# A change to a kernel

A Trainium2 kernel in raw Bass. Each change is traced through the code before it is run; then its result is given, and at the end why.

## The inputs

From the reference program:

~~~python
D_MODEL = 2048
BATCH = 1
SEQ = 256
DEPTH = 2
CHUNK = 64
N_META = 16
ROPE_THETA = 500000.0
NORM_EPS = 1e-5
N_A_LAYERS = DEPTH // 2
N_B_LAYERS = DEPTH - N_A_LAYERS
A_HEADS = 8
A_HEAD_DIM = D_MODEL // (2 * A_HEADS)
A_ROT = A_HEAD_DIM // 4
A_QBLOCK = 128
B_HEAD_DIM = 64
B_Q_HEADS = D_MODEL // B_HEAD_DIM
B_KV_HEADS = 4
B_GROUP = B_Q_HEADS // B_KV_HEADS
B_ROT = B_HEAD_DIM // 4
WINDOW = 128
WINDOW_CHUNKS = WINDOW // CHUNK
DEPTH_2 = 1
Q_BLOCK = 128
SB_HEAD_DIM = 128
SB_WIDTH = D_MODEL // 4
SB_HEADS = SB_WIDTH // SB_HEAD_DIM
FOX_HEAD_DIM = 128
FOX_WIDTH = D_MODEL // 4
FOX_HEADS = FOX_WIDTH // FOX_HEAD_DIM
RWKV_HEAD_DIM = 64
RWKV_WIDTH = D_MODEL // 2
RWKV_HEADS = RWKV_WIDTH // RWKV_HEAD_DIM
DECAY_LORA = 64
AAA_LORA = 64
GATE_LORA = 160
RWKV_IN = 3 * RWKV_WIDTH + DECAY_LORA + AAA_LORA + GATE_LORA
N_BRANCHES = 3
N_IN = 3 * SB_WIDTH + 3 * FOX_WIDTH + FOX_HEADS + RWKV_IN + N_BRANCHES * D_MODEL
D_FF = 4 * D_MODEL
RMS_EPS = 1e-6
def setup_inputs(seed=0):
    out = dict(first_inputs(seed))
    for name, value in second_inputs(seed + 1).items():
        if name != "x":
            out[name + "_2"] = value
    return out
def setup_inputs(seed=0):
    import zlib
    import numpy as np
    out = dict(_drawn_inputs(seed))
    spreads = {}
    factors = {'a_lambda_k2': 3.162,
     'a_subln': 4.431,
     'kv_norm': 8.0,
     'b_norm': 8.0,
     'b_sinks': 8.0,
     'rwkv_k_k_2': 51.884,
     'rwkv_ln_w_2': 2.737,
     'rwkv_ln_b_2': 25.241}
    for name, (base, spread) in spreads.items():
        noise = np.random.default_rng([zlib.crc32(name.encode()), seed]).standard_normal(out[name].shape)
        drawn = base * np.exp(spread * noise) if base else spread * noise
        out[name] = jnp.asarray(drawn.astype(out[name].dtype))
    for name, factor in factors.items():
        out[name] = (out[name] * factor).astype(out[name].dtype)
    return out
~~~

## The kernel

This version passes the check below. Parts that the changes do not touch are left out, as marked.

~~~python
from contextlib import ExitStack
import concourse.bass as bass
import numpy as np
from concourse import mybir
ALU = mybir.AluOpType
ACT = mybir.ActivationFunctionType
F32 = mybir.dt.float32
F32R = mybir.dt.float32r
AX = mybir.AxisListType
D = 2048
SEQ = 256
META = 16
NT = SEQ + META
KT = D // 128
CHUNK = 64
# ... lines 16 to 36 left out
    at, n = {}, 0
    for name, size in sizes:
        at[name] = (n, n + size)
# ... lines 40 to 45 left out
LEVELS = (1, 2, 4, 8, 16, 32)
# ... lines 47 to 53 left out
        self.sem, self.per = sem, len(names)
# ... lines 55 to 57 left out
    def step(self, name):
        self.now += 1
        if self.at_[name] != self.now:
            raise ValueError(f"step {name} out of order, at {self.now}")
        self.now %= self.per
        return 1
    def at(self, name, i=0):
        return self.at_[name] + self.per * i
# ... lines 66 to 77 left out
def build(nc, w, x, params, consts, lora, rows, out, spill):
    with ExitStack() as ctx:
# ... lines 80 to 103 left out
        ps = ctx.enter_context(nc.psum_tensor("ps", [128, 8, 512], F32))
        def c(name, rows=128):
            a, b = C_AT[name]
            return C[0:rows, a:b]
# ... lines 108 to 142 left out
        def tile(pe, phase_name, t, i, per, parts, n, m=128, ready=None, late=()):
# ... lines 144 to 269 left out
        def mm(o, lhsT, rhs, start=True, stop=True):
            return nc.tensor.matmul(o, lhsT, rhs, start=start, stop=stop)
# ... lines 272 to 649 left out
        def start_dve(dve):
# ... lines 651 to 671 left out
            for s in range(4):
                h = slice(8 * (s % 2), 8 * (s % 2) + 8)
                dve.wait_ge(hi_done, s // 2 + 1)
                nc.vector.tensor_tensor(wl[:, s // 2, h, :], raw[:, s, :, :], wh[:, s // 2, h, :].bitcast(F32),
                                        ALU.subtract)\
# ... lines 677 to 713 left out
        def attn_a_sum(pe, i):
            T, V = SA["t"], SA["v"]
            pe.wait_ge(V.sem, V.at("sqs", i))
            mm(ps[:, 2, 0:NT], c("ones"), fa["sqo"][:, 0, :])\
                .then_inc(T.sem, T.step("osum"))
        def attn_a_pe(pe):
# ... lines 720 to 724 left out
            for i in range(HEADS_A):
# ... lines 726 to 763 left out
                for d in range(2):
                    o = ps[:, 6 + d, :]
                    f = slice(128 * d, 128 * d + 128)
                    for n, (v_, w_) in enumerate(((0, 0), (0, 1), (1, 0))):
                        mm(o[:, 0:NT], vs[v_][0:META, 2, f], wms[w_][0:META, :], start=(n == 0), stop=False)
                    for at, tok in ((256, 0), (0, 1)):
                        for v_, w_ in ((0, 0), (0, 1), (1, 0)):
                            ins = mm(o[:, 0:256], vs[v_][:, tok, f], wts[w_][:, at:at + 256], start=False,
# ... lines 772 to 777 left out
        def attn_a_scores(pe, i, lower, upper):
# ... lines 779 to 796 left out
            for tok in range(2):
                for d in range(2):
                    nc.tensor.transpose(ps[:, 2, 256 * tok + 128 * d:256 * tok + 128 * d + 128],
                                        fa["vT"][:, d, 128 * tok:128 * tok + 128], c("ident"))
            for d in range(2):
                ins = nc.tensor.transpose(ps[0:META, 3, 128 * d:128 * d + 128], fa["vT"][:, d, 256:NT], c("ident"))
            ins\
                .then_inc(T.sem, T.step("vt"))
        def attn_a_act(act):
            A, T, V = SA["a"], SA["t"], SA["v"]
            for i in range(HEADS_A):
# ... lines 808 to 824 left out
                for d in range(2):
# ... lines 826 to 828 left out
                    nc.scalar.activation(fa["vT"][:, d, :], ps[:, d, 0:NT], ACT.Copy)\
# ... lines 830 to 877 left out
        def attn_a_dve(dve):
# ... lines 879 to 918 left out
            for i in range(HEADS_A):
# ... lines 920 to 934 left out
                for tok, rows in enumerate((128, 128, META)):
                    src = ps[0:rows, 2 + tok // 2, 256 * (tok % 2):256 * (tok % 2) + 256]
                    dve.wait_ge(A.sem, A.at("vh2" if tok == 2 else "vh1", i))
                    nc.vector.scalar_tensor_tensor(
                        out=vs[1][0:rows, tok, :], in0=src, scalar=st[0:rows, A_COL + tok:A_COL + tok + 1],
                        in1=vs[0][0:rows, tok, :].bitcast(F32), op0=ALU.mult, op1=ALU.subtract)\
# ... lines 941 to 964 left out
                nc.vector.tensor_tensor(wms[1][0:META, :], ps[0:META, 3, 0:NT], wms[0][0:META, :].bitcast(F32), ALU.subtract)\
                    .then_inc(V.sem, V.step("wTml"))
                dve.wait_ge(A.sem, A.at("wT", i))
                nc.vector.tensor_tensor(wts[1][:, 128:512], ps[:, 2, 0:384], wts[0][:, 128:512].bitcast(F32), ALU.subtract)\
# ... lines 969 to 1004 left out
        YB = phase("gain_b", a="y0 y1 y2 y3")["a"]
# ... lines 1006 to 1101 left out
        def turn_kv(pe):
            pe.wait_ge(SK["v"].sem, SK["v"].at("v3"))
            kv = f2["kv"]
            for b in range(5):
                keys = slice(64 * b - 64, 64 * b) if b else slice(NT - 64, NT)
                for k in range(2):
                    for a in range(2):
                        at = 256 * (b % 2) + 128 * k
                        ins = mm(ps[64 * a:64 * a + 64, 4 + b // 2, at:at + 128], kv[:, 2 + k, keys], c("ident"))
            ins\
                .then_inc(SK["t"].sem, SK["t"].step("vt"))
        def attn_b_pe(pe):
# ... lines 1114 to 1116 left out
            def quad(o, lhsT, rhs, start=True, stop=True):
                return nc.tensor.matmul(o, lhsT, rhs, start=start, stop=stop, skip_group_check=True)
# ... lines 1119 to 1122 left out
            for s in range(STEPS_B):
# ... lines 1124 to 1127 left out
                halves = [(slice(64 * a, 64 * a + 64), 2 + a) for a in range(2)]
                for rows, at, keys, to in ((slice(0, 64), 0, slice(0, 80), 48), (slice(64, 128), 64, slice(0, 144), 48),
# ... lines 1130 to 1132 left out
                    for r_, b in halves:
                        ins = quad(ps[rows, b, to + keys.start:to + keys.stop], q[r_, s % 2, at:at + 64],
# ... lines 1135 to 1170 left out
                for b, cols, w_ in ((0, slice(0, 256), w2[:, 256:512]), (1, slice(0, 256), wx[:, 0:256]),
                                    (2, slice(0, 256), wx[:, 256:512]), (3, slice(128, 256), w2[:, 0:128]),
                                    (4, slice(128, 256), w2[:, 128:256])):
                    for a in range(2):
                        r_ = slice(64 * a, 64 * a + 64)
                        ins = quad(o[r_, cols], v2[r_, b, 64 * g:64 * g + 64], w_[r_, :], start=(b == 0),
# ... lines 1177 to 1217 left out
        def attn_b_dve(dve):
# ... lines 1219 to 1240 left out
            flat = ps[:, 4:7, :].rearrange("p a b -> p (a b)")
            nc.vector.tensor_copy(f2["v2"].rearrange("p a b -> p (a b)"), flat[:, 0:1280])\
# ... lines 1243 to 1292 left out
        two = TwoNorms("two", ("fin", "mix_pre"), SEQ, b_out.blocks(),
                       carve([("pairs", 2 * PAIR), ("sq", 2, 2 * SEQ), ("sum", 2 * SEQ), ("gain", KT), ("col", 4), ("rs", SEQ)]))
        NCH = SEQ // CHUNK
# ... lines 1296 to 1298 left out
        SS = phase("rw_small", a="tanh sig0 sig1", v=" ".join(f"d{k} n{k} m{k}" for k in range(3)))
        fr = carve([("pair_y", KT * SEQ), ("gc", 6, 256), ("aq", 8, 128), ("bx", 8, 64), ("cx", 8, 64), ("LT", 8, 64),
                    ("BQ", 8, 64), ("CA", 8, 64), ("CQ", 8, 64), ("X", 8, 64), ("Y", 8, 64), ("bT", 8, 64),
                    ("cT", 8, 64), ("vT", 8, 64), ("gab", 4, 256), ("tab", 4, 256), ("a", 2, 256), ("ec", 2, 256),
                    ("enc", 2, 256), ("t1", 2, 256), ("g", 2, 256), ("bon", 2, 256), ("S", 128), ("R", 128), ("U", 128),
# ... lines 1304 to 1308 left out
        gab, tab, om = fr["gab"], fr["tab"], fr["om"]
        tmp = {n: og[:, 2 * k:2 * k + 2, 0:256] for k, n in enumerate("r k v kk".split())}
        tmp.update({n: fr[n] for n in "a ec enc t1 g bon".split()})
        zs = C[:, C_AT["cos_a"][0]:C_AT["cos_a"][0] + 1024].rearrange("p (a b) -> p a b", a=4)
        H4 = range(4)
        ST = phase("attn_z",
                   a="va abs exp ln relu zm0 zm1 zm2 ew ya fabs fexp fln frelu " + " ".join(f"x{k}" for k in range(8)) + " vb yb",
                   t="z logw ya f wt yb",
                   v="sq_a l m0 m1 fb ya fl ncum fm0 fm1 fm2 sq_b mx0 mx1 nb rr " + " ".join(f"n{k}" for k in range(8)) + " wt yb")
# ... lines 1318 to 1326 left out
        def zz_pe(pe):
            A, T, V = ST["a"], ST["t"], ST["v"]
            L, W, pr, vv = fz["p"], fz["q"], fz["p"], fz["vv"]
            def value_tile(t, between=None):
                k = VALUES.index(t) % 4
                if t == 8:
                    pe.wait_ge(two.V.sem, two.V.at(f"x{KT - 1}"))
                if t == 23:
                    pe.wait_ge(V.sem, V.at("ya"))
                token_tile(pe, FIRST["zz"] + t, 0, k, (ps[:, 4, :], ps[:, 5, :]), hh, hl, between=between)\
                    .then_inc(tile_done, 1)
            def dense(ts):
                for t in ts:
# ... lines 1340 to 1348 left out
                    elif t >= 2:
                        pe.wait_ge(two.V.sem, two.V.at(f"z{t - 2}"))
                    acc = ps[:, 6 + t % 2, :]
                    if t == 3:
                        opening(pe, "zz", acc, hh, hl, SEQ, Quarters(two.V, "l_"), t).then_inc(tile_done, 1)
                    elif t < 3:
                        for k in range(6):
                            if t == 0 and k in (0, 3):
                                pe.wait_ge(two.V.sem, two.V.at("l11" if k == 0 else "l15"))
                            if t == 0 and k == 4:
                                two.pe_sum(pe)
                            if t == 1 and k == 1:
                                two.pe_all(pe)
# ... lines 1362 to 1367 left out
            def weigh(k, step):
                for h in H4:
                    o = ps[:, 4 + h // 2, 256 * (h % 2):256 * (h % 2) + 256]
                    mm(o, vv[:, 4 * k + h, 0:128], W[:, h, 0:256], stop=False)
                    ins = mm(o[:, 128:256], vv[:, 4 * k + h, 128:256], W[:, h, 256:384], start=False)
# ... lines 1373 to 1376 left out
            for h in H4:
                mm(ps[:, h, 0:256], zk_a[:, h, 0:128], zq_a[:, h, :])
# ... lines 1379 to 1384 left out
            for h in H4:
# ... lines 1386 to 1388 left out
                on_mask(o[:, 128:256], c("ones"), L[:, h, 256:384])
# ... lines 1390 to 1395 left out
            weigh(0, "ya")
# ... lines 1397 to 1422 left out
            weigh(1, "yb")
            dense(range(30, 33))
        def zz_act(act):
# ... lines 1426 to 1429 left out
            def land(ts):
                for t in ts:
# ... lines 1432 to 1443 left out
                    else:
# ... lines 1445 to 1447 left out
                        nc.scalar.activation(tmp["rkv"[q]][:, p_, :], acc, ACT.Copy, scale=om[:, p_, q:q + 1])\
                            .then_inc(SZ.sem, SZ.step(f"z{t}"))
            two.act_root(act)
            act.dma_start(fr["lw"], lora[:, 0:2, :]).then_inc(lora_in, 16)
            land(range(0, 1))
            two.act_pair(act, 0)
            two.act_pair(act, 1)
            land(range(1, 2))
            two.act_pair(act, 2)
            two.act_pair(act, 3)
            land(range(2, 9))
            act.wait_ge(two.V.sem, two.V.at(f"x{KT - 1}"))
# ... lines 1460 to 1478 left out
            mask = c("not_after").unsqueeze(1).to_broadcast([128, 4, 128])
            for k in range(3):
                nc.scalar.activation(ps[:, 0:4, 128 * k:128 * k + 128], mask, ACT.Copy, scale=0.0 if k == 1 else 1.0)\
# ... lines 1482 to 1488 left out
            act.wait_ge(T.sem, T.at("ya"))
            nc.scalar.activation(yh[:, 0:4, :], ybank, ACT.Copy)\
                .then_inc(A.sem, A.step("ya"))
# ... lines 1492 to 1504 left out
            S = SS["a"]
            act.wait_ge(SS["v"].sem, SS["v"].at("m0"))
            nc.scalar.activation(zs[0:64, 0, :], zs[0:64, 0, :], ACT.Tanh)\
                .then_inc(S.sem, S.step("tanh"))
            act.wait_ge(SS["v"].sem, SS["v"].at("m2"))
            nc.scalar.activation(zs[:, 1, :], zs[:, 1, :], ACT.Sigmoid)\
                .then_inc(S.sem, S.step("sig0"))
            nc.scalar.activation(zs[32:64, 2, :], zs[32:64, 2, :], ACT.Sigmoid)\
                .then_inc(S.sem, S.step("sig1"))
# ... lines 1514 to 1526 left out
            act.wait_ge(T.sem, T.at("yb"))
            nc.scalar.activation(yh[:, 4:8, :], ybank, ACT.Copy)\
                .then_inc(A.sem, A.step("yb"))
            land(range(30, 33))
        def zz_dve(dve):
            A, T, V, Q = ST["a"], ST["t"], ST["v"], SS["v"]
            flat = "p a b -> p (a b)"
# ... lines 1534 to 1536 left out
            dve.wait_ge(two.V.sem, two.V.at("z2"))
# ... lines 1538 to 1540 left out
            nc.vector.scalar_tensor_tensor(out=L.rearrange(flat), in0=fz["q"].rearrange(flat), scalar=-1.0,
                                                  in1=u.rearrange(flat), op0=ALU.mult, op1=ALU.subtract)\
# ... lines 1543 to 1552 left out
            for k, (name, j, rows, t) in enumerate((("mu_wa", 0, slice(0, 128), 12), ("mu_g", 0, slice(0, 128), 14),
# ... lines 1554 to 1558 left out
                nc.vector.tensor_tensor(old[rows, 1:256], x_[:, 0:255], x_[:, 1:256], ALU.subtract)\
# ... lines 1560 to 1569 left out
            dve.wait_ge(A.sem, A.at("ya"))
            nc.vector.tensor_tensor(yl[:, 0:4, :], ybank, yh[:, 0:4, :].bitcast(F32), ALU.subtract)\
                .then_inc(V.sem, V.step("ya"))
# ... lines 1573 to 1576 left out
            nc.vector.tensor_tensor_scan(f[0:4, 0, :], c("ones", 4)[:, 0:1].to_broadcast([4, 256]),
                                                f[0:4, 1, :], 0.0, ALU.mult, ALU.add)\
                .then_inc(V.sem, V.step("ncum"))
            mask = c("future").unsqueeze(1).to_broadcast([128, 4, 128])
            dve.wait_ge(A.sem, A.at("ew"))
            for k in range(2):
                nc.vector.tensor_copy(ps[:, 0:4, 256 * k:256 * k + 128], mask)\
# ... lines 1584 to 1610 left out
            def landed(t):
                p_, q = (t - 27) // 3, (t - 27) % 3
                o = tmp["rkv"[q]][:, p_, 1:256]
# ... lines 1614 to 1618 left out
                landed(t)
            dve.wait_ge(A.sem, A.at("yb"))
            nc.vector.tensor_tensor(yl[:, 4:8, :], ybank, yh[:, 4:8, :].bitcast(F32), ALU.subtract)\
                .then_inc(V.sem, V.step("yb"))
            for t in (30, 31, 32):
                landed(t)
        lv = LEVELS[1:]
        ROUNDS = RW_TILES // 2
        NB = 2 * NCH
        SH = phase("rw_head", v="kk0 kk1", a="sqk nrm", t="kk")
        SLR = phase("low_rank", t="lora")["t"]
        SW = phase("rwkv",
                   a="w0 w1 a0 a1 g ea ec enc end vT bT cT " + " ".join(f"t1_{b}" for b in lv)
# ... lines 1632 to 1639 stand in the diff
        SF = phase("fill", a="f0 f1 f2 f3 f4 g4 f5 f6 f7 f8 f9 f10 f11 f12 f13 f14 f15 g15")["a"]
        SL = phase("land", v="l5 l6 l7 l8 l9 l10")["v"]
        SHB = phase("first_half", t="b4 b15")["t"]
        SKN = phase("key_norm", v="max rec kkn")["v"]
        SMA = phase("merge_a", v="prod sum")["v"]
        SMB = phase("merge_b", v="prod sum")["v"]
        SY = phase("split_yc", a="h0 h1", v="l0 l1")
        Xv = {"M": (fr["M"], fr["cx"])}
        LAND = {5: ("r", 0), 6: ("k", 0), 7: ("v", 0), 8: ("r", 1), 9: ("k", 1), 10: ("v", 1)}
        def col(pair, k):
            at = P_AT["rw"][0] + 10 * pair + k
            return P[:, at:at + 1]
        def in_pairs(x):
            return x.rearrange("p (a n) t -> p a (n t)", a=2)
        def halves():
            return (slice(0, 64), slice(64, 128))
# ... lines 1656 to 1671 left out
        def fill(pe, i, parts):
            for part in parts:
# ... lines 1674 to 1679 left out
                if t in (4, 15):
                    if k == 0:
                        pe.wait_ge(ST["v"].sem, ST["v"].at("yb"))
# ... lines 1683 to 1705 left out
                if k < 4:
                    for kt in range(4 * k, 4 * k + 4):
                        mm(acc, wh[:, slot, kt, :], hh[:, kt, 0:SEQ], start=(kt == 0), stop=False)
                        mm(acc, wh[:, slot, kt, :], hl[:, kt, 0:SEQ], start=False, stop=False)
                else:
                    pe.wait_ge(lo_done, 2 * q + k - 3)
                    for kt in range(8 * (k - 4), 8 * (k - 4) + 8):
                        ins = mm(acc, wl[:, slot, kt, :], hh[:, kt, 0:SEQ], start=False, stop=(kt == 15))
# ... lines 1714 to 1729 left out
        def gate_out(act, i, t):
# ... lines 1731 to 1742 left out
            else:
                z_, p_ = LAND[t]
                if t == 5:
                    act.wait_ge(SW["v"].sem, SW["v"].at("rkk", i))
                if t == 7:
                    act.wait_ge(SW["v"].sem, SW["v"].at("bonus", i))
                    act.wait_ge(SW["t"].sem, SW["t"].at("tr", i))
                nc.scalar.activation(tmp[z_][:, p_, :], acc, ACT.Copy,
# ... lines 1751 to 1762 left out
        def land(dve, i, t):
# ... lines 1764 to 1766 left out
            o = tmp[z_][:, p_, 1:256]
# ... lines 1768 to 1781 left out
        def rwkv_pe(pe):
            A, T, V, HA, HT, HV = SW["a"], SW["t"], SW["v"], SH["a"], SH["t"], SH["v"]
            aq, bx, cx, S, lw = fr["aq"], fr["bx"], fr["cx"], fr["S"], fr["lw"]
            X, Y, T1 = fr["X"], fr["Y"], tmp["enc"].rearrange("p a (n t) -> p (a n) t", t=CHUNK)
            id64 = c("id64")
            def quad(o, lhsT, rhs, start=True, stop=True):
                return nc.tensor.matmul(o, lhsT, rhs, start=start, stop=stop, skip_group_check=True)
            cells = [(b, p_, NCH * p_ + b, halves()[r], halves()[r ^ p_])
                     for b in range(NCH) for p_ in range(2) for r in range(2)]
            def norm_kk(i):
                pe.wait_ge(HA.sem, HA.at("sqk", i))
                mm(ps[:, 3, :], c("hones"), fr["CA"].rearrange("p a b -> p (a b)"))\
                    .then_inc(HT.sem, HT.step("kk"))
            def low_rank(i):
                pe.wait_ge(lora_in, 16 * i + 16)
                for p_ in range(2):
                    f = slice(256 * p_, 256 * p_ + 256)
                    mm(ps[:, 0, f], lw[0:64, p_, 0:128], zs[0:64, 0, :])
                    mm(ps[:, 1, f], lw[64:128, p_, 0:128], zs[64:128, 0, :])
                for p_ in range(2):
                    f = slice(256 * p_, 256 * p_ + 256)
                    mm(ps[:, 2, f], lw[:, p_, 128:256], zs[:, 1, :], stop=False)
                    ins = mm(ps[:, 2, f], lw[32:64, p_, 256:384], zs[32:64, 2, :], start=False)
# ... lines 1805 to 1808 left out
            for i in range(ROUNDS):
                if i == 0:
                    fill(pe, i, range(0, 10))
                    norm_kk(0)
                    fill(pe, i, range(10, 36))
                else:
                    fill(pe, i, range(0, 36))
                pe.wait_ge(V.sem, V.at("c", i))
                for b, p_, k, r_, h_ in cells:
                    quad(ps[h_, p_, 128 * b:128 * b + 128], bx[r_, k, :], aq[r_, k, :])
                for b, p_, k, r_, h_ in cells:
                    quad(ps[h_, 2 + p_, 128 * b:128 * b + 128], cx[r_, k, :], aq[r_, k, :])
                pe.wait_ge(V.sem, V.at("rkk", i))
                for b, p_, k, r_, h_ in cells:
                    ins = quad(ps[h_, 4 + p_, 64 * b:64 * b + 64], aq[r_, k, 0:64], bx[r_, k, :])
# ... lines 1824 to 1842 stand in the diff
                for step, l in enumerate(lv):
                    pe.wait_ge(V.sem, V.at(f"M{l}", i))
                    if step:
                        pe.wait_ge(V.sem, V.at(f"X{lv[step - 1]}", i))
                    M = Xv["M"][step % 2]
                    for b, p_, k, r_, h_ in cells:
                        ins = quad(ps[r_, 4 + p_, 64 * b:64 * b + 64], M[h_, k, :], X[h_, k, :])
                    ins\
# ... lines 1851 to 1864 stand in the diff
                pe.wait_ge(V.sem, V.at(f"Y{lv[-1]}", i))
                pe.wait_ge(A.sem, A.at("vT", i))
                chunk = [[(64 * p_, p_, k, r_, h_) for b, p_, k, r_, h_ in cells[4 * n:4 * n + 4]] for n in range(NCH)]
                def ahead_r(n):
                    for at, p_, k, r_, h_ in chunk[n]:
                        ins = quad(ps[r_, 4 + p_, 0:64], fr["CA"][h_, k, :], fr["vT"][h_, k, :], stop=(n == 0))
                    return ins
                def ahead_y(n):
                    for at, p_, k, r_, h_ in chunk[n]:
                        quad(ps[r_, p_, 64 * n:64 * n + 64], fr["vT"][h_, k, :], fr["CQ"][h_, k, :], start=(n == 0),
                             stop=False)
                ahead_r(0)\
                    .then_inc(T.sem, T.step("R0"))
                ahead_y(0)
                for n in range(NCH):
                    two, y_ = chunk[n], slice(64 * n, 64 * n + 64)
# ... lines 1881 to 1891 stand in the diff
                        ins = quad(ps[h_, 4 + p_, 64:128], Y[r_, k, :], fr["R"][r_, at:at + 64])
                    ins\
                        .then_inc(T.sem, T.step(f"U{n}"))
# ... lines 1895 to 1906 stand in the diff
                        .then_inc(T.sem, T.step(f"y{n}"))
                    fill(pe, i, range(70 + 4 * n, 72 + 4 * n))
                pe.wait_ge(V.sem, V.at("ys", i))
                mm(ps[:, 5, :], c("hones"), tmp["t1"].rearrange("p a b -> p (a b)"))\
                    .then_inc(T.sem, T.step("mean"))
                fill(pe, i, range(84, 86))
                if i < ROUNDS - 1:
                    norm_kk(i + 1)
                    low_rank(i + 1)
                fill(pe, i, range(86, 88))
                pe.wait_ge(A.sem, A.at("sqy", i))
                mm(ps[:, 4, :], c("hones"), tmp["t1"].rearrange("p a b -> p (a b)"))\
                    .then_inc(T.sem, T.step("var"))
                fill(pe, i, range(88, 96))
        def rwkv_act(act):
            A, T, V, HA, HT, HV = SW["a"], SW["t"], SW["v"], SH["a"], SH["t"], SH["v"]
            flat = "p a b -> p (a b)"
            def decays(i):
                act.wait_ge(V.sem, V.at("cb", i))
                nc.scalar.activation(ps[:, 0, :], tmp["t1"].rearrange(flat), ACT.Exp, scale=-DECAY)\
                    .then_inc(A.sem, A.step("ea"))
                nc.scalar.activation(ps[:, 5, :], tmp["ec"].rearrange(flat), ACT.Exp, scale=-DECAY)\
                    .then_inc(A.sem, A.step("ec"))
                act.wait_ge(A.sem, A.at("g", i))
                nc.scalar.activation(ps[:, 2, :], tmp["ec"].rearrange(flat), ACT.Exp, scale=DECAY)\
                    .then_inc(A.sem, A.step("enc"))
                ends = tmp["ec"][:, :, CHUNK - 1:SEQ:CHUNK]
                act.wait_ge(A.sem, A.at("enc", i))
                nc.scalar.activation(ends, ends, ACT.Exp, scale=-DECAY)\
                    .then_inc(A.sem, A.step("end"))
            def head(i):
                act.wait_ge(HV.sem, HV.at("kk1", i))
                nc.scalar.activation(fr["CA"].rearrange("p (a n) t -> p a (n t)", a=2), tmp["kk"], ACT.Square)\
# ... lines 1940 to 1943 left out
            for i in range(ROUNDS):
# ... lines 1945 to 1955 left out
                if i < ROUNDS - 1:
                    act.dma_start(fr["lw"], lora[:, 2 * i + 2:2 * i + 4, :]).then_inc(lora_in, 16)
# ... lines 1958 to 1961 left out
                nc.scalar.activation(tmp["g"].rearrange(flat), ps[:, 2, :], ACT.Copy)\
# ... lines 1963 to 1971 left out
                nc.scalar.activation(in_pairs(fr["vT"]), ps[:, 2:4, 0:256], ACT.Copy)\
                    .then_inc(A.sem, A.step("vT"))
                nc.scalar.activation(in_pairs(fr["bT"]), ps[:, 0:2, 0:256], ACT.Copy, scale=-1.0)\
                    .then_inc(A.sem, A.step("bT"))
                nc.scalar.activation(in_pairs(fr["cT"]), ps[:, 0:2, 256:512], ACT.Copy)\
                    .then_inc(A.sem, A.step("cT"))
                take(act, i, 7)
                for k, l in enumerate(lv):
                    act.wait_ge(T.sem, T.at(f"T{l}", i))
                    nc.scalar.activation(tmp["enc"], ps[:, 4:6, 0:256], ACT.Copy)\
# ... lines 1982 to 1988 left out
                for n in range(NCH):
                    act.wait_ge(T.sem, T.at(f"U{n}", i))
                    nc.scalar.activation(fr["U"].rearrange("p (a b) -> p a b", a=2), ps[:, 4:6, 64:128], ACT.Copy)\
# ... lines 1992 to 2001 left out
                nc.scalar.activation(tmp["t1"], tmp["enc"], ACT.Square)\
# ... lines 2003 to 2013 left out
        def rwkv_dve(dve):
            A, T, V, HA, HT, HV = SW["a"], SW["t"], SW["v"], SH["a"], SH["t"], SH["v"]
            aq, bx, cx, S = fr["aq"], fr["bx"], fr["cx"], fr["S"]
            flat = "p a b -> p (a b)"
            r, k, v, kk, ec, enc, t1 = (tmp[n] for n in "r k v kk ec enc t1".split())
            g, bon = tmp["g"], tmp["bon"]
            def mask(name):
                return c(name).unsqueeze(1).to_broadcast([128, NB, 64])
            def mask4(name):
                return c(name).unsqueeze(1).unsqueeze(1).to_broadcast([128, 2, NCH, 64])
            def blocks(x):
                return x.rearrange("p a (n t) -> p a n t", t=CHUNK)
# ... lines 2026 to 2046 left out
            for i in range(ROUNDS):
                dve.wait_ge(A.sem, A.at("w1", i))
                nc.vector.tensor_tensor_scan(ec.rearrange(flat), c("reset"), ps[:, 0, :], 0.0, ALU.mult, ALU.add)\
                    .then_inc(V.sem, V.step("cum"))
                dve.wait_ge(V.sem, V.at("cum", i))
                if i:
                    dve.wait_ge(V.sem, V.at("gy", i - 1))
                nc.vector.tensor_tensor(t1.rearrange(flat), ec.rearrange(flat), ps[:, 0, :], ALU.subtract)\
                    .then_inc(V.sem, V.step("cb"))
# ... lines 2056 to 2064 left out
                dve.wait_ge(V.sem, V.at("am1", i))
                nc.vector.scalar_tensor_tensor(out=k, in0=pair(4), scalar=1.0, in1=k, op0=ALU.add, op1=ALU.mult)\
                    .then_inc(V.sem, V.step("k2"))
                dve.wait_ge(A.sem, A.at("ea", i))
                dve.wait_ge(SKN.sem, SKN.at("kkn", i))
                nc.vector.tensor_tensor(of(aq[:, :, 0:64]), blocks(kk), blocks(pair(0)), ALU.mult)\
                    .then_inc(V.sem, V.step("a"))
                dve.wait_ge(A.sem, A.at("ec", i))
                nc.vector.tensor_tensor(of(aq[:, :, 64:128]), blocks(r), blocks(pair(5)), ALU.mult)\
                    .then_inc(V.sem, V.step("q"))
                dve.wait_ge(V.sem, V.at("a", i))
                nc.vector.tensor_tensor(kk, kk, pair(1), ALU.mult)\
                    .then_inc(V.sem, V.step("ka"))
                dve.wait_ge(A.sem, A.at("enc", i))
                dve.wait_ge(V.sem, V.at("ka", i))
                nc.vector.tensor_tensor(of(bx), blocks(kk), blocks(pair(2)), ALU.mult)\
# ... lines 2081 to 2088 left out
                dve.wait_ge(V.sem, V.at("rk1", i))
                nc.vector.tensor_tensor(enc, pair(5), k, ALU.mult)\
                    .then_inc(V.sem, V.step("rkk"))
                merge(dve, i, SMA, 0, "g4")
                dve.wait_ge(T.sem, T.at("grams", i))
                lt = ps[:, 0:2, :].rearrange("p a (n t) -> p (a n) t", t=128)
                cc = ps[:, 2:4, :].rearrange("p a (n t) -> p (a n) t", t=128)
                nc.vector.tensor_tensor(fr["LT"], lt[:, :, 0:64], mask("strict"), ALU.mult)\
                    .then_inc(V.sem, V.step("LT"))
                nc.vector.scalar_tensor_tensor(out=fr["BQ"], in0=lt[:, :, 64:128], scalar=-1.0, in1=mask("incl"),
                                               op0=ALU.mult, op1=ALU.mult)\
                    .then_inc(V.sem, V.step("BQ"))
                nc.vector.tensor_tensor(fr["CA"], cc[:, :, 0:64], mask("strict"), ALU.mult)\
# ... lines 2102 to 2120 stand in the diff
                    .then_inc(V.sem, V.step("x0"))
                dve.wait_ge(V.sem, V.at("x0", i))
                nc.vector.tensor_tensor(of(fr["X"]), mask4("id64"), first_x, ALU.subtract)\
                    .then_inc(V.sem, V.step("x1"))
# ... lines 2125 to 2132 stand in the diff
                for step, l in enumerate(lv):
                    dve.wait_ge(T.sem, T.at(f"dY{l}", i))
                    if l != lv[-1]:
# ... lines 2136 to 2144 stand in the diff
                    if step != 1:
                        land(dve, i, {0: 7, 2: 8, 3: 9, 4: 10}[step])
                for n in range(NCH):
                    dve.wait_ge(T.sem, T.at(f"R{n}", i))
                    nc.vector.tensor_copy(fr["R"].rearrange("p (a b) -> p a b", a=2), ps[:, 4:6, 0:64])\
                        .then_inc(V.sem, V.step(f"R{n}"))
                    if n == NCH - 1:
                        break
                    dve.wait_ge(T.sem, T.at(f"y{n}", i))
                    end = ec[:, :, CHUNK * (n + 1) - 1:CHUNK * (n + 1)].to_broadcast([128, 2, 64])
                    S3 = S.rearrange("p (a b) -> p a b", a=2)
                    if n == 0:
                        nc.vector.tensor_tensor(S3, ps[:, 2:4, 0:64], end, ALU.mult)\
                            .then_inc(V.sem, V.step("P0"))
                    else:
                        nc.vector.tensor_tensor(ps[:, 2:4, 0:64], S3, ps[:, 2:4, 0:64], ALU.add)\
                            .then_inc(V.sem, V.step(f"S{n}"))
                        dve.wait_ge(V.sem, V.at(f"S{n}", i))
# ... lines 2163 to 2171 left out
                nc.vector.scalar_tensor_tensor(out=enc, in0=pair(5), scalar=-1.0 / 64, in1=t1,
# ... lines 2173 to 2180 left out
                nc.vector.tensor_tensor(pair(5), enc, pair(4), ALU.mult)\
# ... lines 2182 to 2188 left out
                nc.vector.tensor_tensor(pair(5), pair(5), bon, ALU.add)\
# ... lines 2190 to 2194 left out
            nc.vector.tensor_tensor(yl[:, 0:6, :], og[:, 8:14, 0:256], yh[:, 0:6, :].bitcast(F32), ALU.subtract)\
                .then_inc(SY["v"].sem, SY["v"].step("l0"))
            dve.wait_ge(SY["a"].sem, SY["a"].at("h1"))
            nc.vector.tensor_tensor(yl[:, 6:8, :], og[:, 14:16, 0:256], yh[:, 6:8, :].bitcast(F32), ALU.subtract)\
# ... lines 2199 to 2256 left out
        def bc_dve(dve):
            dve.wait_ge(SGC.sem, SGC.at("g9"))
            dve.wait_ge(SMB.sem, SMB.at("sum", ROUNDS - 1))
            def rest(t):
                f = slice(2 * t, 2 * t + 2)
                dve.wait_ge(split_m.A.sem, split_m.A.at(f"h{t}"))
                nc.vector.tensor_tensor(hl[:, f, 0:SEQ], xT[:, f, 0:SEQ], hh[:, f, 0:SEQ].bitcast(F32), ALU.subtract)\
# ... lines 2264 to 2291 left out
        row = fx["mg"][:, 8:16, :].rearrange("p a b -> p (a b)")
# ... lines 2293 to 2295 left out
        sums = ps[:, 6, 0:4].rearrange("p (a b) -> p a b", b=2)[:, :, 0]
# ... lines 2297 to 2306 left out
        def column_sums(pe, src, steps):
            for b in range(2):
                ins = mm(ps[:, 6, 2 * b:2 * b + 2], src[:, 128 * b:128 * b + 128], c("ones")[:, 0:2])
            ins.then_inc(steps.sem, steps.step("sum"))
        def spread_column(pe, col, steps):
            for b in range(2):
                ins = mm(factor[:, 128 * b:128 * b + 128], col[:, b:b + 1].to_broadcast([128, 128]), c("ident"))
# ... lines 2314 to 2398 left out
                    act.wait_ge(V.sem, V.at("both"))
# ... lines 2400 to 2423 left out
        def mix_dve(dve):
            A, T, V = SX["a"], SX["t"], SX["v"]
            a, b = (P_AT[g][0] for g in ("mix_post", "mlp_pre"))
            nc.vector.tensor_tensor(fx["both"], P[:, a:a + KT], P[:, b:b + KT], ALU.mult)\
                .then_inc(V.sem, V.step("both"))
# ... lines 2429 to 2455 left out
            def rest(k):
                f, n, u_ = piece(k)
                dve.wait_ge(A.sem, A.at(f"n{k}"))
                nc.vector.tensor_tensor(hl[:, f, 0:SEQ], u_, hh[:, f, 0:SEQ].bitcast(F32), ALU.subtract)\
# ... lines 2460 to 2551 left out
        def mlp_dve(dve):
# ... lines 2553 to 2603 left out
            def body(i):
                for t in range(16):
# ... lines 2606 to 2612 left out
                    nc.vector.tensor_tensor(gl[:, t, :], sq, gh[:, t, :].bitcast(F32), ALU.subtract)\
# ... lines 2614 to 2686 left out
        def _(act):
# ... lines 2688 to 2692 left out
            b_out.act(act, two)
# ... lines 2694 to 2699 left out
        def _(dve):
# ... lines 2701 to 2711 left out
            two.dve_gain(dve)
            b_out.dve_early(dve, two)
            two.dve_col(dve)
            two.dve_pair(dve)
# ... lines 2716 to 2735 left out
        def _(pool):
            def rest(i, s):
# ... lines 2738 to 2740 left out
                nc.gpsimd.tensor_tensor(wl[:, s // 2, h, :], raw[:, s, :, :],
                                        wh[:, s // 2, h, :].bitcast(F32), ALU.subtract)\
# ... lines 2743 to 2745 left out
            for low_, high_ in ((1, FIRST["b"] // 2), (FIRST["b"] // 2, third_), (third_ + 1, N_TILES // 2)):
# ... lines 2747 to 2751 left out
                if high_ == third_:
# ... lines 2753 to 2755 left out
                    for s in range(2):
                        h = slice(8 * s, 8 * s + 8)
                        nc.gpsimd.tensor_tensor(third_l[:, h, :], raw[:, 2 + s, :, :], third_h[:, h, :].bitcast(F32),
                                                ALU.subtract)\
# ... lines 2760 to 2762 left out
def constants():
    q = np.arange(128)
    same = (q[:, None] // 64) == (q[None, :] // 64)
    col, row = q[None, :], q[:, None]
    t = {
        "ident": np.eye(128), "ones": np.ones((128, 128)), "hones": same, "tri": row >= col,
        "after": col > row, "not_after": np.where(col <= row, NEG, 0), "future": np.where(col > row, NEG, 0),
    }
    own, half = row % 64, col[:, 0:64]
    t["id64"], t["strict"], t["incl"] = own == half, own < half, own <= half
    for b in LEVELS:
        t[f"lev{b}"] = (own // (2 * b) == half // (2 * b)) & ((own // b) % 2 == 0) & ((half // b) % 2 == 1)
    t["lev1t"] = (own // 2 == half // 2) & (own % 2 == 1) & (half % 2 == 0)
    t["reset"] = np.broadcast_to(np.arange(512) % 64 != 0, (128, 512))
    pos = np.concatenate([np.arange(SEQ) + META, np.arange(META)]).astype(np.float32)
    for name, dim in (("a", 32), ("b", 16)):
        inv = np.float32(ROPE_THETA) ** (-np.arange(0, dim, 2, dtype=np.float32) / np.float32(dim))
        ang = (pos[None, :] * inv[:, None]).astype(np.float32)
        cos, sin = np.ones((128, NT)), np.zeros((128, NT))
# ... lines 2782 to 2795 left out
def lay_out(w):
    tiles = np.zeros((128, N_TILES, TILE), np.float32)
# ... lines 2798 to 2886 left out
    for k, key in enumerate(("q1", "k1", "q2", "k2")):
# ... lines 2888 to 2907 left out
    tiles, lora, p = lay_out(w)
# ... lines 2909 to 2918 left out
~~~

## The check

Each version is built for the chip and then run in the instruction-level simulator with its race detector on. The run must end, and the outputs must be finite and agree with the reference within bounds. A version can fail by a data race, a semaphore race, a deadlock, NaN or inf, wrong values, a read of memory that it has not written, or a refusal by the build. The simulator fills memory that was never written with NaN and refuses most reads of bytes that still belong to an earlier tile.

## Change 1, to the kernel above

~~~diff
--- before.py
+++ after.py
@@ -1632,8 +1632,8 @@
                      + " " + " ".join(f"U{n}" for n in range(NCH)) + " sqy root",
                    t="grams bon tr " + " ".join(f"T{b} dY{b}" for b in lv)
                      + " " + " ".join(f"R{n} U{n} y{n}" for n in range(NCH)) + " mean var",
-                   v="cum cb am0 am1 k2 a q ka b c rk0 rk1 rkk LT BQ CA CQ ya0 ya1 bonus x0 x1 M2 yb0 yb1 "
-                     "M4 X2 Y2 M8 X4 Y4 M16 X8 Y8 M32 X16 Y16 Y32 "
+                   v="cum cb am0 am1 k2 a q ka b c rk0 rk1 rkk LT BQ CA CQ ya0 ya1 yb0 yb1 yb2 bonus0 bonus1 bonus x0 x1 M2 "
+                     "M4 X2 y2 z2 Y2 M8 X4 y4 z4 Y4 M16 X8 y8 z8 Y8 M32 X16 y16 z16 Y16 y32 z32 Y32 "
                      + " ".join(f"R{n} S{n} P{n}" if 0 < n < NCH - 1 else (f"R{n} P{n}" if n == 0 else f"R{n}")
                                 for n in range(NCH))
                      + " ys yc grec gn gl0 gl1 gb gy")
@@ -1824,19 +1824,19 @@
                 ins\
                     .then_inc(T.sem, T.step("grams"))
                 for p_ in range(2):
-                    ins = mm(ps[:, 4 + p_, 256:512], c("hones"), tmp["enc"][:, p_, :])
+                    for r in range(2):
+                        r_, h_ = halves()[r], halves()[r ^ p_]
+                        ins = quad(ps[h_, 4 + p_, 256:512], c("ones")[r_, 0:64], tmp["enc"][r_, p_, :])
                 ins\
                     .then_inc(T.sem, T.step("bon"))
                 fill(pe, i, range(36, 42))
-                pe.wait_ge(V.sem, V.at("ya1", i))
+                pe.wait_ge(V.sem, V.at("yb2", i))
                 for at, src in ((0, bx), (256, cx)):
                     for b, p_, k, r_, h_ in cells:
                         quad(ps[h_, p_, at + 64 * b:at + 64 * b + 64], src[r_, k, :], id64[r_, :])
                 for b, p_, k, r_, h_ in cells:
-                    quad(ps[h_, 2 + p_, 64 * b:64 * b + 64], tmp["v"][r_, p_, CHUNK * b:CHUNK * b + CHUNK], id64[r_, :])
-                for b, p_, k, r_, h_ in cells:
-                    if p_:
-                        ins = quad(ps[r_, 2, 256 + 64 * b:320 + 64 * b], bx[r_, k, :], aq[r_, k, 0:64])
+                    ins = quad(ps[h_, 2 + p_, 64 * b:64 * b + 64], tmp["v"][r_, p_, CHUNK * b:CHUNK * b + CHUNK],
+                               id64[r_, :])
                 ins\
                     .then_inc(T.sem, T.step("tr"))
                 fill(pe, i, range(42, 48))
@@ -1851,14 +1851,14 @@
                         .then_inc(T.sem, T.step(f"T{l}"))
                     fill(pe, i, range(48 + 4 * step, 50 + 4 * step))
                     pe.wait_ge(A.sem, A.at(f"t1_{l}", i))
-                    pe.wait_ge(V.sem, V.at(f"Y{lv[step - 1]}" if step else "yb1", i))
+                    pe.wait_ge(V.sem, V.at(f"Y{lv[step - 1]}" if step else "yb2", i))
                     for b in range(NCH):
                         own = cells[4 * b:4 * b + 4]
                         for b, p_, k, r_, h_ in own:
                             if l != lv[-1]:
                                 quad(ps[h_, 4 + p_, 256 + 64 * b:320 + 64 * b], Y[r_, k, :], T1[r_, k, :])
                         for b, p_, k, r_, h_ in own:
-                            ins = quad(ps[r_, 3, 64 * k:64 * k + 64], T1[r_, k, :], Y[r_, k, :])
+                            ins = quad(ps[h_, 3 - p_, 64 * b:64 * b + 64], T1[r_, k, :], Y[r_, k, :])
                     ins\
                         .then_inc(T.sem, T.step(f"dY{l}"))
                     fill(pe, i, range(50 + 4 * step, 52 + 4 * step))
@@ -1881,11 +1881,11 @@
                     if n:
                         pe.wait_ge(V.sem, V.at(f"P{n - 1}", i))
                         for at, p_, k, r_, h_ in two:
-                            ins = quad(ps[r_, 4 + p_, 0:64], aq[r_, k, 0:64], S[r_, at:at + 64], start=False)
+                            quad(ps[r_, 4 + p_, 0:64], aq[r_, k, 0:64], S[r_, at:at + 64], start=False)
+                        for at, p_, k, r_, h_ in two:
+                            ins = quad(ps[r_, p_, y_], S[r_, at:at + 64], aq[r_, k, 64:128], start=False, stop=False)
                         ins\
                             .then_inc(T.sem, T.step(f"R{n}"))
-                        for at, p_, k, r_, h_ in two:
-                            quad(ps[r_, p_, y_], S[r_, at:at + 64], aq[r_, k, 64:128], start=False, stop=False)
                     fill(pe, i, range(68 + 4 * n, 70 + 4 * n))
                     pe.wait_ge(V.sem, V.at(f"R{n}", i))
                     for at, p_, k, r_, h_ in two:
@@ -1895,12 +1895,12 @@
                     if n < NCH - 1:
                         for at, p_, k, r_, h_ in two:
                             quad(ps[r_, 2 + p_, 0:64], fr["cT"][h_, k, :], fr["vT"][h_, k, :], stop=False)
+                        ahead_y(n + 1)
                     pe.wait_ge(A.sem, A.at(f"U{n}", i))
                     if n < NCH - 1:
                         for at, p_, k, r_, h_ in two:
                             quad(ps[r_, 2 + p_, 0:64], fr["bT"][h_, k, :], fr["U"][h_, at:at + 64], start=False)
                         ahead_r(n + 1)
-                        ahead_y(n + 1)
                     for at, p_, k, r_, h_ in two:
                         ins = quad(ps[r_, p_, y_], fr["U"][h_, at:at + 64], fr["BQ"][h_, k, :], start=False)
                     ins\
@@ -2102,19 +2102,26 @@
                     .then_inc(V.sem, V.step("CA"))
                 nc.vector.tensor_tensor(fr["CQ"], cc[:, :, 64:128], mask("incl"), ALU.mult)\
                     .then_inc(V.sem, V.step("CQ"))
-                first_y = (lt[:, 0:4, 0:64], ps[:, 2, 256:512].rearrange("p (n t) -> p n t", t=CHUNK))
-                def begin_y(p_, name):
+                first_y = (lt[:, 0:4, 0:64], lt[:, 4:8, 0:64])
+                across = tuple(zip(halves(), reversed(halves())))
+                def mask_y(p_, name):
                     nc.vector.tensor_tensor(first_y[p_], first_y[p_], mask("lev1")[:, 0:4, :], ALU.mult)\
-                        .then_inc(V.sem, V.step(f"{name}0"))
-                    dve.wait_ge(V.sem, V.at(f"{name}0", i))
-                    nc.vector.tensor_tensor(fr["Y"][:, 4 * p_:4 * p_ + 4, :], mask("id64")[:, 0:4, :], first_y[p_],
-                                            ALU.subtract)\
-                        .then_inc(V.sem, V.step(f"{name}1"))
+                        .then_inc(V.sem, V.step(name))
+                    dve.wait_ge(V.sem, V.at(name, i))
                 dve.wait_ge(V.sem, V.at("LT", i))
-                begin_y(0, "ya")
+                mask_y(0, "ya0")
+                nc.vector.tensor_tensor(fr["Y"][:, 0:4, :], mask("id64")[:, 0:4, :], first_y[0], ALU.subtract)\
+                    .then_inc(V.sem, V.step("ya1"))
+                mask_y(1, "yb0")
+                for (r_, h_), name in zip(across, ("yb1", "yb2")):
+                    nc.vector.tensor_tensor(fr["Y"][r_, 4:8, :], mask("id64")[r_, 0:4, :], first_y[1][h_], ALU.subtract)\
+                        .then_inc(V.sem, V.step(name))
                 dve.wait_ge(T.sem, T.at("bon", i))
-                nc.vector.tensor_tensor(bon, ps[:, 4:6, 256:512], v, ALU.mult)\
-                    .then_inc(V.sem, V.step("bonus"))
+                nc.vector.tensor_tensor(bon[:, 0, :], ps[:, 4, 256:512], v[:, 0, :], ALU.mult)\
+                    .then_inc(V.sem, V.step("bonus0"))
+                for (r_, h_), name in zip(across, ("bonus1", "bonus")):
+                    nc.vector.tensor_tensor(bon[r_, 1, :], ps[h_, 5, 256:512], v[r_, 1, :], ALU.mult)\
+                        .then_inc(V.sem, V.step(name))
                 land(dve, i, 5)
                 first_x = ps[:, 4:6, 0:256].rearrange("p a (n t) -> p a n t", t=CHUNK)
                 nc.vector.tensor_tensor(first_x, first_x, mask4("lev1t"), ALU.mult)\
@@ -2125,8 +2132,6 @@
                 nc.vector.tensor_tensor(fr["M"], fr["LT"], mask(f"lev{lv[0]}"), ALU.mult)\
                     .then_inc(V.sem, V.step(f"M{lv[0]}"))
                 dve.wait_ge(T.sem, T.at("tr", i))
-                dve.wait_ge(A.sem, A.at("vT", i))
-                begin_y(1, "yb")
                 nc.vector.tensor_tensor(cx, fr["LT"], mask(f"lev{lv[1]}"), ALU.mult)\
                     .then_inc(V.sem, V.step(f"M{lv[1]}"))
                 land(dve, i, 6)
@@ -2136,9 +2141,13 @@
                         nc.vector.tensor_tensor(in_pairs(fr["X"]), in_pairs(fr["X"]), ps[:, 4:6, 256:512],
                                                 ALU.subtract)\
                             .then_inc(V.sem, V.step(f"X{l}"))
-                    nc.vector.tensor_tensor(fr["Y"].rearrange(flat), fr["Y"].rearrange(flat), ps[:, 3, :],
-                                            ALU.subtract)\
-                        .then_inc(V.sem, V.step(f"Y{l}"))
+                    own = fr["Y"][:, 0:4, :].rearrange(flat)
+                    nc.vector.tensor_tensor(own, own, ps[:, 3, 0:256], ALU.subtract)\
+                        .then_inc(V.sem, V.step(f"y{l}"))
+                    for (r_, h_), name in zip(across, "zY"):
+                        other = fr["Y"][r_, 4:8, :].rearrange(flat)
+                        nc.vector.tensor_tensor(other, other, ps[h_, 2, 0:256], ALU.subtract)\
+                            .then_inc(V.sem, V.step(f"{name}{l}"))
                     if step + 2 < len(lv):
                         nc.vector.tensor_tensor(Xv["M"][step % 2], fr["LT"], mask(f"lev{lv[step + 2]}"), ALU.mult)\
                             .then_inc(V.sem, V.step(f"M{lv[step + 2]}"))
~~~

### Trace

1. The hunks, in order.
- H1: the `v=` step list gains `yb2`, `bonus0`, `bonus1`, `y{l}`, `z{l}`; the `yb*` names move ahead of `bonus`.
- H2a: the `hones` matmul into `ps[:, 4+p_, 256:512]` becomes four `quad`s with `c("ones")[r_, 0:64]`, output half `h_`.
- H2b: the wait before the transposes goes from `ya1` to `yb2`; the extra gram into `ps[r_, 2, 256:512]` is removed; `tr` rides on the last v transpose.
- H3: wait `yb1` becomes `yb2`; dY goes to `ps[h_, 3 - p_, 64b:64b+64]` instead of `ps[r_, 3, 64k:...]`.
- H4: the `R{n}` increment moves behind the `S·aq` matmuls into banks 0/1.
- H5: `ahead_y(n + 1)` moves ahead of the wait on ACT `U{n}`.
- H6: `first_y[1]` becomes bank 1, read across halves; `bon` becomes three instructions.
- H7: DVE drops the wait on `A.at("vT")` and `begin_y(1)`.
- H8: the Y update becomes three instructions reading banks 3 and 2.

2. Do the step names come in list order? DVE issues CQ, ya0, ya1, yb0, yb1, yb2, bonus0, bonus1, bonus, x0, x1, M2, M4. Step 0 (l=2) gives X2, y2, z2, Y2, then `M{lv[2]}` = M8. Step 3 (l=16) gives X16 y16 z16 Y16 with no M, since 5 < 5 is false. Step 4 gives y32 z32 Y32. `zip(across, "zY")` yields z before Y. The list matches, so `step` raises nothing. The T names keep their order.

3. H2a values. For p_=0, h_=r_: ones[64,64]ᵀ · enc[r_] is the per-head sum of `hones`. For p_=1 the sum of head r_ lands in half h_ = the other half. DVE reads `ps[h_, 5, 256:512]` for `bon[r_, 1, :]`, with `across` = ((0:64, 64:128), (64:128, 0:64)). This undoes the swap. Each quad has start=True on its own bank and quadrants. The bits it clears belong to the grams in columns 0:256, single matmuls whose data stay. `ones` is the 128×128 constant, and `[64:128, 0:64]` starts at the same partition as `enc[r_]`. `enc` is covered by the earlier `rkk` wait. Row tiles 0 and 64 write one bank in different quadrants, and the Trainium skill's PSUM page names the collision for one bank and quadrant. The values hold.

4. H6 values. The grams write `ps[h_, p_, 128b:128b+128] = bx[r_]ᵀ aq[r_]`. The removed gram was `bx[r_,k]ᵀ aq[r_,k,0:64]` at r_. So `lt[:, 4:8, 0:64]` (bank 1) holds the same numbers at h_. Masks use `row % 64`, so `lev1` is the same on both halves. `Y[r_, 4:8] = id64[r_] − first_y[1][h_]` equals the old Y.

5. H6 legality. Each instruction has one PSUM input. The SBUF input and the output start at r_, and the PSUM input starts at h_. The Trainium skill's VectorE page says the compiler compares start partitions of SBUF inputs only, and the hang case needs two SBUF inputs. Starts are 0 or 64 with 64 partitions, so both rules are met. The same holds for `bon` and H8.

6. H6 ordering. Is the in-place mask of bank 1 ordered behind its readers? LT reads those columns and `dve.wait_ge(V.sem, V.at("LT", i))` precedes. BQ reads columns 64:128, other bytes, same engine. yb1 and yb2 follow the `yb0` wait inside `mask_y`. PE overwrites banks 0–3 only after `yb2`, and the count reaching `yb2` includes LT, BQ, CA, CQ and ya1. `bon` reads follow `T.at("bon")`. ACT's `vT` copy has its wait in left-out lines. This hunk is closed by the `yb2` wait.

7. H7. The `vT` wait protected DVE's access to bank 2 against ACT's copy of `ps[:, 2:4, 0:256]`. DVE now touches banks 2/3 first after `T.at("dY2")`. dY2 follows `pe.wait_ge(A.sem, A.at("t1_2"))`, and `t1_2` is counted after vT, bT, cT on A's semaphore. That also orders the PE write of dY into bank 2 behind the vT copy. M4 into `cx` keeps `T.at("tr")`, which still sits behind the `cx` transposes, matmuls completing in order.

8. H3/H8. dY for p_=0 goes to bank 3 at r_, columns 64b; `own` reads `ps[:, 3, 0:256]` for k=0..3. For p_=1 it goes to bank 2 at h_; `other` reads `ps[h_, 2, 0:256]` into `Y[r_, 4:8]`. Step 0 waits `yb2`; step 1 waits `Y2`, step 4 waits `Y16`, each the last of its three reads. The `cT·vT` write to `ps[r_, 2+p_, 0:64]` follows the wait on `Y32`. Consecutive y, z, Y write disjoint parts of Y. DVE's rewrite of Y at the next level is behind dY via PE, which waited on the previous Y. The accumulator bank of `fill` is in left-out lines. Nothing printed is unordered.

9. H4. `R{n}` fires later, behind the readers of S. DVE's copy of `ps[:, 4:6, 0:64]` is only delayed, and the added matmuls need only `P{n-1}`, already awaited. No cycle arises.

10. H5 accumulation. Only `ahead_y(0)` has start=True; it clears the bits of banks 0/1 per half. For n=0, `ahead_y(1)` writes columns 64:128 with clear bits and overwrites, then `U·BQ` adds into 0:64. For n=1, `S·aq` adds onto 64:128, `ahead_y(2)` fills 128:192, and `U·BQ` adds. For n=3 there is no ahead call. No start=True on banks 0/1 lies between the old and new place; the `cT` start is on banks 2/3.

11. H5 ordering. What did the `U{n}` wait give `ahead_y`? Its inputs `vT` and `CQ` are covered by the `vT` and `Y32` waits. ACT's U copy reads banks 4/5, while `ahead_y` writes banks 0/1. `ahead_r`, which clears banks 4/5, stays behind the wait. DVE in this loop reads banks 4/5 and 2/3. ACT's bT and cT reads of banks 0/1 precede `t1_32`. The move drops no needed order.

12. Weighing. Step order, half swaps, written-bits and waits all close on printed lines. The riskiest new access is the PE write of dY into bank 2 with DVE's cross-half read after the `vT` wait is gone. It is closed by `pe.wait_ge(A.sem, A.at(f"t1_{l}", i))` and the `Y{lv[step - 1]}` wait. A refusal of the cross-half operands is the remaining lesser risk. The forecast is a pass.

Verdict before the run: it passes the check (chance of passing: 80 in 100).

### Result

The version passed the check. It also gave the right result on a Trainium2 chip.

## Why change 1 passed

A near version failed with a data race:

~~~text
PsumBankConflict: PSUM bank conflict (core 0): PE WRITE(ps) and the earlier PE WRITE(ps) both use PSUM bank 1, partitions 0-31, and nothing orders them: the earlier instruction is PE instruction #9595 and engine PE is only synchronized with PE instructions through #9592. PSUM collision: two Tensor Engine matmuls from different row tiles (stationary operands at SBUF partitions 0 and 64, tiling mode 64x64) write the same PSUM bank quadrant (partitions 0-63 and 0-63) without ordering. The PE array runs different row tiles of one tiling mode concurrently; on trn2 this is NRT error 1004 (PSUM_COLLISION) at 4 or more fp32 columns per matmul and silently wrong sums at 1-2 columns.
[cut]
~~~

From that version to this one:

~~~diff
--- before.py
+++ after.py
@@ -1882,9 +1882,9 @@
                         pe.wait_ge(V.sem, V.at(f"P{n - 1}", i))
                         for at, p_, k, r_, h_ in two:
-                            ins = quad(ps[r_, 4 + p_, 0:64], aq[r_, k, 0:64], S[r_, at:at + 64], start=False)
+                            quad(ps[r_, 4 + p_, 0:64], aq[r_, k, 0:64], S[r_, at:at + 64], start=False)
+                        for at, p_, k, r_, h_ in two:
+                            ins = quad(ps[r_, p_, y_], S[r_, at:at + 64], aq[r_, k, 64:128], start=False, stop=False)
                         ins\
                             .then_inc(T.sem, T.step(f"R{n}"))
-                        for at, p_, k, r_, h_ in two:
-                            quad(ps[r_, p_, y_], S[r_, at:at + 64], aq[r_, k, 64:128], start=False, stop=False)
                     fill(pe, i, range(68 + 4 * n, 70 + 4 * n))
                     pe.wait_ge(V.sem, V.at(f"R{n}", i))
~~~

The weakest place is `ahead_y(n + 1)`, now issued before the wait on `U{n}`. The rule, from the message and the Trainium skill's PSUM page: matmuls from different row tiles of one tiling mode run concurrently and may not write one bank and quadrant unordered. For `p_ = 1`, `S·aq` writes `ps[r_, 1, y_]` from row tile `r_`. `ahead_y` writes `ps[r_, 1, ...]` from `fr["vT"][h_, k, :]`, the other row tile. Different columns do not separate them.

The shown hunk keeps it right. `R{n}` now rides on the last `S·aq` matmul, DVE's `R{n}` waits for it, and `pe.wait_ge(V.sem, V.at(f"R{n}", i))` precedes `ahead_y(n + 1)`.

In the near version the increment sat on the last `aq·S` matmul, before the four `S·aq` matmuls. The message says PE was synchronized through #9592 only. The earlier write is #9595, third after it, which fits `p_ = 1`, `r_ = 0:64`: bank 1, row tile 0. The message does not name the later write; it is likely `ahead_y` from row tile 64.

The starting kernel had the same early increment. There `pe.wait_ge(A.sem, A.at(f"U{n}", i))` stood before `ahead_y`, and T's `U{n}` follows `S·aq`. The near version on the chip: not run.

The trace in hindsight. The pass was forecast without the deciding cause. Step 9 saw the moved `R{n}` increment only as a delay and tested for a cycle.

Step 11 is false: "The move drops no needed order." The `U{n}` wait ordered `ahead_y`'s row-tile-`h_` write into bank 1 behind the row-tile-`r_` `S·aq` write; only the moved increment restores that order.

Step 8's "Nothing printed is unordered" skipped the row-tile test. dY with `p_ = 1` writes bank 2 half `h_` from row tile `r_`, and the later `cT·vT` writes stand behind `Y32`, so it holds.

Steps 6 and 8 left ACT's `vT` wait and `fill`'s bank to left-out lines, so step 12's "all close on printed lines" is false. Step 12 also named the dY write as the riskiest access and missed `ahead_y`. The build and the chip run settle step 5's cross-half operands.

To carry over. When a matmul is moved ahead of a PE wait, or a PE increment is moved, list the row tile and the bank and quadrant of each nearby PSUM write. Two writes from different row tiles of one tiling mode into one bank and quadrant need between them a PE wait that follows, directly or through another engine that waited (as DVE's `R{n}` here), from an increment on the earlier one or on a later matmul, or an explicit drain, even at disjoint columns.
